# A change to a kernel

A Trainium2 kernel in raw Bass. Each change is traced through the code before it is run; then its result is given, and at the end why.

## The inputs

From the reference program:

~~~python
D_MODEL = 1024
BATCH = 1
SEQ = 256
DEPTH = 1
D_MIX = 1024
HG_HEADS = 4
HG_KDIM = 128
HG_VDIM = 128
HG_WIDTH = HG_HEADS * HG_VDIM
HG_CHUNK = 64
SW_HEADS = 4
SW_HDIM = 64
SW_WIDTH = SW_HEADS * SW_HDIM
SW_PATTERNS = ((128, 1), (512, 4), (2048, 16))
SW_BLOCK = 128
RK_HEADS = 4
RK_HDIM = 64
RK_WIDTH = RK_HEADS * RK_HDIM
RK_DECAY_LORA = 64
RK_AAA_LORA = 64
RK_MV_LORA = 32
RK_GATE_LORA = 128
RK_GN_EPS = 64e-5
HG_IN = 4 * HG_WIDTH
SW_IN = 3 * SW_WIDTH
RK_IN = 3 * RK_WIDTH + RK_DECAY_LORA + RK_AAA_LORA + RK_GATE_LORA
N_IN = HG_IN + SW_IN + RK_IN
D_FF = 2816
CONV_W = 3
PLE_DIM = 256
NORM_EPS = 1e-6
MEM_LEN = 256
EPS = 1e-6
NEG_INF = -1e30
CONV_WIDTH = 512
CONV_KERNEL = 31
NSA_HEADS = 8
HEAD_DIM = 64
NSA_WIDTH = NSA_HEADS * HEAD_DIM
NSA_KV_GROUPS = 2
HEADS_PER_GROUP = NSA_HEADS // NSA_KV_GROUPS
KV_WIDTH = NSA_KV_GROUPS * HEAD_DIM
MIX_WIDTH = CONV_WIDTH + NSA_WIDTH
ROT_DIM = HEAD_DIM // 4
ROPE_THETA = 500000.0
CMP_BLOCK = 32
CMP_STRIDE = 16
def setup_inputs(seed=0):
    out = dict(first_inputs(seed))
    for name, value in second_inputs(seed + 1).items():
        if name != "x":
            out[name + "_2"] = value
    return out
def setup_inputs(seed=0):
    import zlib
    import numpy as np
    out = dict(_drawn_inputs(seed))
    spreads = {}
    factors = {'norm_mix_g': 3.71,
     'norm_ffn_g': 4.109,
     'norm_ple_g': 8.0,
     'final_norm_g': 2.787,
     'hgrn_gnorm_g': 7.196,
     'rwkv_w2': 8.0,
     'rwkv_a0': 4.623,
     'rwkv_a2': 5.119,
     'rwkv_k_k': 6.656,
     'rwkv_k_a': 4.307,
     'rwkv_ln_w': 8.0,
     'rwkv_ln_b': 8.0,
     'ffn_conv_b': 4.439,
     'mix_norm_g_2': 5.917,
     'conv_dw_b_2': 3.35,
     'conv_ln_g_2': 6.249,
     'conv_ln_b_2': 7.512,
     'cmp_pos_2': 8.0,
     'cmp_b1_2': 8.0,
     'cmp_b2_2': 8.0,
     'mem_q_norm_g_2': 8.0,
     'mem_kv_norm_g_2': 8.0,
     'peer_norm_g_2': 8.0,
     'peer_w_q_2': 4.173,
     'peer_sub_keys_2': 4.145,
     'peer_u_2': 4.582,
     'peer_v_2': 4.157,
     'final_norm_g_2': 2.823}
    for name, (base, spread) in spreads.items():
        noise = np.random.default_rng([zlib.crc32(name.encode()), seed]).standard_normal(out[name].shape)
        drawn = base * np.exp(spread * noise) if base else spread * noise
        out[name] = jnp.asarray(drawn.astype(out[name].dtype))
    for name, factor in factors.items():
        out[name] = (out[name] * factor).astype(out[name].dtype)
    return out
~~~

## The kernel

This version passes the check below. Parts that the changes do not touch are left out, as marked.

~~~python
import concourse.bass as bass
import numpy as np
from concourse import mybir
from contextlib import ExitStack
F32 = mybir.dt.float32
F32R = mybir.dt.float32r
I32 = mybir.dt.int32
U32 = mybir.dt.uint32
ALU = mybir.AluOpType
ACT = mybir.ActivationFunctionType
AX = mybir.AxisListType
P = 128
T = 256
TT = T // P
D = 1024
KD = D // P
CW = 512
UNIT = 1024
UNITS = 4
EPS = 1e-6
NEG = -1e30
HG_H, HG_K, HG_C = 4, 128, 64
RK_H, RK_N, RK_C = 4, 64, 64
# ... lines 24 to 29 left out
CONV_K, CONV_T = 31, 4
CONV_PE = 20
NSA_H, NSA_G, NSA_D = 8, 2, 64
# ... lines 33 to 41 left out
EARLY = EARLY_SELECT + EARLY_GATES
# ... lines 43 to 50 left out
BY_HALVES = ((0, 0), (0, 1), (1, 0), (1, 1), (0, 2), (0, 3), (1, 2), (1, 3))
# ... lines 52 to 55 left out
STREAM = {}
# ... lines 57 to 60 left out
    STREAM[_name] = (_at, _count)
# ... lines 62 to 64 left out
    plan, at = {}, 0
# ... lines 66 to 80 left out
    first = []
    for level in range(LEVELS):
        b = 2 << level
        left, right = i % b < b // 2, i % b >= b // 2
# ... lines 85 to 108 left out
        self.sem, self.chained, self.n, self.steps, self.known = sem, chained, 0, [], {}
        self.strand, self.last = "main", {"main": 0}
    def now(self):
        return (self.sem, self.last[self.strand])
    def wait(self, *needs):
        for need in needs:
            if need is None or need[1] <= 0:
                continue
            sem, value = need
            if self.known.get(id(sem), 0) < value:
                self.known[id(sem)] = value
                self.steps.append(lambda e, sem=sem, value=value: e.wait_ge(sem, value))
    def do(self, f, *needs, own=None):
        self.wait(*needs)
        if self.chained if own is None else own:
            self.wait(self.now())
        self.n += 1
        self.last[self.strand] = self.n
        self.steps.append(lambda e: f(e).then_inc(self.sem, 1))
        return self.now()
    def quiet(self, f, *needs):
        self.wait(*needs)
        self.steps.append(f)
# ... lines 132 to 136 left out
        self.pairs, self.free, self.strand = pairs, [()] * (2 * len(pairs)), "main"
        self.turn = {"main": 0}
        self.range = {"main": (4, 4)}
    def take(self, n=1):
        lo, count = self.range[self.strand]
        turn = self.turn[self.strand]
        if n == 2 and turn % 2:
            turn += 1
        at = lo + turn % count
        self.turn[self.strand] = turn + n
        needs = [x for b in range(at, at + n) for x in self.free[b]]
        return at, self.pairs[at // 2][:, at % 2 * 512:(at % 2 + n) * 512], needs
    def release(self, at, n, *tokens):
        for b in range(at, at + n):
            self.free[b] = tokens
def build(nc, stream, cols, rows, consts0, consts1, consts2, x, mem, positions, small_w, cmp_w1, cmp_w2, peer_keys, p_t, out):
    ctx = ExitStack()
    with ctx:
        def sb(name, shape, dt=F32):
            return ctx.enter_context(nc.sbuf_tensor(name, shape, dt))
        def sem(name):
            return ctx.enter_context(nc.semaphore(name))
        raw = [sb(f"raw{i}", [P, UNIT]) for i in range(UNITS)]
        w_hi = [sb(f"w_hi{i}", [P, UNIT], F32R) for i in range(2)]
        w_lo = [sb(f"w_lo{i}", [P, UNIT], F32R) for i in range(2)]
        x_hi, x_lo = sb("x_hi", [P, KD, T], F32R), sb("x_lo", [P, KD, T], F32R)
# ... lines 163 to 171 left out
        ps_chunk = [ctx.enter_context(nc.psum_tensor(f"ps_chunk{i}", [P, 1024], F32)) for i in range(2)]
        ps_misc = ctx.enter_context(nc.psum_tensor("ps_misc", [P, 4, 512], F32))
        misc = ps_misc[:, :, :].rearrange("p b n -> p (b n)")
        banks = Banks([ps_chunk[0][:, :], ps_chunk[1][:, :], misc[:, 0:1024], misc[:, 1024:2048]])
        s_w = [sem(f"s_w{i}") for i in range(UNITS)]
        s_hi1, s_hi = sem("s_hi1"), sem("s_hi")
        s_lo1, s_lo = sem("s_lo1"), sem("s_lo")
        s_use1, s_use = sem("s_use1"), sem("s_use")
        s_ev = sem("s_ev")
# ... lines 181 to 187 left out
        def c(name, i=0, n=1):
            return col[:, COLS[name][0] + i:COLS[name][0] + i + n]
# ... lines 190 to 212 left out
        chunk_at = [0]
# ... lines 214 to 218 left out
        def mm(out, lhsT, rhs, start=True, stop=True):
            return lambda e: e.matmul(out, lhsT, rhs, start=start, stop=stop, skip_group_check=True)
# ... lines 221 to 293 left out
        def over_chunks(lane, first, count, body):
            def run(e):
# ... lines 296 to 299 left out
                pairs = (end - n) // 2
# ... lines 301 to 310 left out
        def split_hi(e, q, n, width=CW):
            e.wait_ge(s_w[q], n * 16 + 16)
            for part, used_up, made in ((0, s_use1, s_hi1), (1, s_use, s_hi)):
                if not isinstance(n, int) or UNITS * n + q >= 2:
                    e.wait_ge(used_up, n * UNITS + (q - 1))
                s = slice(part * CW, part * CW + width)
                e.activation(w_hi[q % 2][:, s], raw[q][:, s], ACT.Copy).then_inc(made, 1)
        def split_lo(e, q, n, parts=(0, 1), width=CW):
            for part, high, made in [((0, s_hi1, s_lo1), (1, s_hi, s_lo))[i] for i in parts]:
                e.wait_ge(high, n * UNITS + (q + 1))
                s = slice(part * CW, part * CW + width)
                e.tensor_tensor(w_lo[q % 2][:, s], raw[q][:, s], w_hi[q % 2][:, s].bitcast(F32),
                                ALU.subtract).then_inc(made, 1)
        halves_of_unit = ((0, s_lo1, s_use1), (1, s_lo, s_use))
        split_ahead = [1]
        def split_chunks(first, count, act_hooks=(), dve_hooks=(), more=0, ahead=2):
            begin = split_ahead[0]
            split_ahead[0] = ahead
            for lane, split, hooks in ((act, split_hi, act_hooks), (dve, split_lo, dve_hooks)):
# ... lines 330 to 340 left out
                def run(e, body=body, split=split, hooks=hooks):
                    body(e, first, 0, False, begin)
                    n, end = first + 1, first + count + min(more, 1)
                    pairs = (end - n) // 2
# ... lines 345 to 358 left out
                    else:
                        for hook in hooks:
                            if hook:
                                hook(e, (n - 1) % 2, n - 1)
                        for q in range(1, ahead):
                            split(e, q, n)
# ... lines 365 to 401 stand in the diff
                        last.then_inc(used_up, 1)
            over_chunks(pe, first, count, body)
            return first, count
        s_eva = sem("s_eva")
        out_of_dense, half_out_of_dense = [0], [0]
        def woven_split(u):
            if not split_up_to[0] == u < dense_end[0]:
                return
            split_up_to[0] += 1
            width = widths.get(u // UNITS, CW)
# ... lines 412 to 418 stand in the diff
            def run(e):
                e.wait_ge(made, u + 1)
                if token_major:
# ... lines 422 to 451 stand in the diff
                for b in ((0, 1) if token_major and q == UNITS - 1 else (q // 2,) if not token_major and q % 2 else ()):
                    def run(e, b=b):
                        e.wait_ge(s_use, u + 1)
                        s = slice(b * CW, b * CW + width)
                        e.activation(evac(n)[:, s], ps_chunk[n % pairs][:, s],
                                     func(n)).then_inc((s_eva, s_ev)[b], 1)
                    act.quiet(run)
                    if b == 0:
                        half_out_of_dense[0] = n + 1
# ... lines 461 to 467 stand in the diff
                        products(u, part, some)
                        if (part, some) == (0, 0):
                            woven_split(u + 1)
                        yield
                evacuate(u)
                if u % UNITS == UNITS - 1:
                    out_of_dense[0] = chunk_at[0] = u // UNITS + 1
        split_up_to, dense_end, dense_number = [0], [UNITS * STREAM["w_out"][0] + 1], {}
        def dense_again(first, end):
            split_up_to[0], dense_end[0] = UNITS * first + split_ahead[0], UNITS * end + 1
            split_ahead[0] = 1
            pool.wait((s_lo1, split_up_to[0]))
        def evacuated(n, *lanes):
# ... lines 481 to 483 left out
            for lane in lanes:
                lane.wait((s_ev, n))
        def half_evacuated(n, *lanes):
# ... lines 487 to 489 left out
            for lane in lanes:
                lane.wait((s_eva, dense_number[n - 1]))
        def copy_hook(first, dst):
            def hook(e, slot, m):
                e.wait_ge(s_use, m * UNITS + UNITS)
                at = m - first
                e.activation(dst(at) if isinstance(at, int) else dst(bass.ds(at, 1)), ps_chunk[slot][:, :],
                             ACT.Copy).then_inc(s_ev, 1)
# ... lines 498 to 500 left out
        PART, BIAS, ROOT, INV = 0, 4, 6, 8
        diagonal = picks[:, 0, :].rearrange("p (t n) -> p t n", t=TT)
        s_part, s_sum = sem("s_part"), sem("s_sum_h")
# ... lines 504 to 509 left out
        def inverse_root(squared, bias, *needs, scale=1.0 / D):
            made = []
            for t in range(TT):
                root = act.do(lambda e, t=t: e.activation(ss[:, ROOT + t:ROOT + t + 1], ss[:, 2 + t:3 + t], ACT.Sqrt,
                                                          scale=scale, bias=bias(t)), squared[t], *needs, own=False)
                dve.do(lambda e, t=t: e.reciprocal(ss[:, INV + t:INV + t + 1], ss[:, ROOT + t:ROOT + t + 1]), root)
                made.append(dve.do(lambda e, t=t: e.tensor_scalar(diagonal[:, t, :], ident, ss[:, INV + t:INV + t + 1],
                                                                  None, ALU.mult)))
            return made
        def keep_warm(n):
            at, ps, free = banks.take()
            pe.wait(*free)
            for _ in range(n):
# ... lines 523 to 538 stand in the diff
            for i, s in enumerate(srcs):
                done = pe.do(lambda e, i=i, s=s: e.transpose(ps[0:rows_out, i * P:(i + 1) * P], s, ident),
                             *needs, *free)
            tokens = evac(ps[0:rows_out, 0:len(srcs) * P], done)
# ... lines 543 to 563 stand in the diff
                if lane is act:
                    return (act.do(lambda e: e.activation(dst, ps, ACT.Copy), done),)
                return (dve.do(lambda e: e.tensor_copy(dst, ps), done),)
            return evac
        def softmax(products, heads, length, scale, add, mult, gate, weights, needs, stats):
# ... lines 569 to 583 left out
            if mult is None and length >= P:
                v = dve.do(lambda e: e.tensor_scalar(top, top, -1.0, None, ALU.mult))
                yield
                for hd in range(heads):
                    a = act.do(lambda e, hd=hd: e.activation(weights[:, hd, :], weights[:, hd, :], ACT.Exp,
                                                             bias=top[:, hd:hd + 1], accum_out=den[:, hd:hd + 1]),
                               v, own=False)
# ... lines 591 to 602 left out
            dve.do(lambda e: e.reciprocal(den, den))
            if gate is not None:
                dve.do(lambda e: e.tensor_tensor(den, den, gate, ALU.mult))
# ... lines 606 to 611 stand in the diff
                if m == first:
                    e.wait_ge(s_use, m * UNITS + UNITS)
                    e.tensor_tensor(h[:, :, 0:CW], h[:, :, 0:CW],
                                    ps_chunk[slot][:, :].rearrange("p (t n) -> p t n", t=TT), ALU.add).then_inc(s_ev, 1)
# ... lines 616 to 623 stand in the diff
                e.sem_inc(s_ev, 1)
            def first_squares(e, slot, m):
                if m == first:
                    e.wait_ge(s_ev, first + 1)
                    for t in range(TT):
                        e.activation(xn[:, t, 0:CW], h[:, t, 0:CW], ACT.Square,
                                     accum_out=ss[:, PART + t:PART + t + 1]).then_inc(s_part, 1)
                    e.activation(ss[:, 15:16], c("one"), ACT.Sqrt)
            split_chunks(first, count, act_hooks=(None, first_squares), dve_hooks=(add,))
# ... lines 633 to 638 stand in the diff
                e.wait_ge(s_use, first * UNITS + 6)
                e.tensor_tensor(h[:, :, 0:CW], h[:, :, 0:CW],
                                ps_chunk[first % 2][:, :].rearrange("p (t n) -> p t n", t=TT), ALU.add).then_inc(s_ev, 1)
            def first_squares(e):
                e.wait_ge(s_ev, first + 1)
                for t in range(TT):
                    e.activation(xn[:, t, 0:CW], h[:, t, 0:CW], ACT.Square,
                                 accum_out=ss[:, PART + t:PART + t + 1]).then_inc(s_part, 1)
                e.activation(ss[:, 15:16], c("one"), ACT.Sqrt)
# ... lines 648 to 655 stand in the diff
                e.sem_inc(s_ev, 1)
# ... lines 657 to 678 stand in the diff
        added_by = {}
        def half_of_x(src, half, t):
            def evac(ps, done):
                hi, lo = (a[:, 4 * half:4 * half + 4, t * P:(t + 1) * P] for a in (x_hi, x_lo))
                ps = ps.rearrange("p (k n) -> p k n", n=P)
                a = act.do(lambda e: e.activation(hi, ps, ACT.Copy), done, own=False)
                return (dve.do(lambda e: e.tensor_tensor(lo, ps, hi.bitcast(F32), ALU.subtract), a, own=False),)
            return turn([src[:, t, k * P:(k + 1) * P] for k in range(4)], [dve.now()], evac)
        def normed_x(gain, added, *bias_made, warm=12):
# ... lines 688 to 694 stand in the diff
        strict, inclusive, head_ones = masks[:, 7, :], masks[:, 8, :], masks[:, 9, :]
        restart = k1[:, 10 * P:10 * P + D]
        sw_held = k1[:, 10 * P + D:10 * P + D + 512].rearrange("p (t n) -> p t n", t=TT)
# ... lines 698 to 704 left out
        keep_warm(18)
        prepare_root()
        squared = [square(t, slice(0, D), 2 + t, have_x[t]) for t in range(TT)]
# ... lines 708 to 719 stand in the diff
        zi, zg = (Z[:, n, :].rearrange("p (t n) -> p t n", t=TT) for n in (5, 6))
        zv = Z[:, 7, :].rearrange("p (t n) -> p t n", t=TT)
        base = used[0]
        def hgrn():
            K, LF, B, KL = cut(D), cut(D), cut(D), cut(D)
# ... lines 725 to 742 left out
            for level in range(-1, LEVELS):
                if level < 0:
                    q_l, k_l, mask, v = zq, K, masks[:, 6, :], dve.now()
                else:
                    b = 2 << level
                    view = lambda a, b=b: a.rearrange("p (m b) -> p m b", b=b)
                    left = lambda a, b=b, view=view: view(a)[:, :, 0:b // 2]
# ... lines 750 to 776 left out
            last = view(B)[:, :, HG_C - 1:HG_C]
# ... lines 778 to 871 left out
        def rwkv():
# ... lines 873 to 876 left out
            U, RH = picks[:, 2, :], cut(T)
# ... lines 878 to 1109 left out
        def memory_tokens():
# ... lines 1111 to 1119 left out
            v = dve.do(lambda e: e.tensor_scalar(h[:, 0, :], h[:, 0, :], ss[:, 4:5], None, ALU.mult))
            a = act.do(lambda e: e.activation(h[:, 1, :], h[:, 1, :], ACT.Copy, scale=ss[:, 5:6]), a)
            yield
# ... lines 1123 to 1130 stand in the diff
        kv = nc.dram_tensor("memory_kv", [4, P, UNIT], F32, kind="Internal").ap()
        s_kv = [sem(f"s_kv{slot}") for slot in range(2)]
        tokens_turned, first_chunks_read = [], []
# ... lines 1134 to 1140 stand in the diff
            yield from dense(*STREAM["w_in token"], True, lambda n: Z[:, n, :])
            yield
            while not (tokens_turned and first_chunks_read):
                yield "early"
            k_first, v_first = STREAM["mem_k"][0], STREAM["mem_v"][0]
            for first, token_major in ((k_first, False), (v_first, True)):
                for n in (first, first + 1):
                    act.wait(*first_chunks_read, *[(s_kv[n % 2], 16)] * (n > k_first + 1))
                    yield from dense(n, 1, token_major, lambda n: Z[:, n % 2, :], *tokens_turned)
                    act.quiet(lambda e, n=n: e.dma_start(kv[n - k_first], Z[:, n % 2, :]).then_inc(s_kv[n % 2], 16),
# ... lines 1151 to 1154 left out
        weave(MIXERS_ORDER, dense=(0, 2, dense_chunks()), rwkv=(4, 4, rwkv()), hgrn=(2, 2, hgrn_and_windows()),
              memory=(0, 2, memory_tokens()))
        act.wait((s_kv[0], 32), (s_kv[1], 32))
        dve.wait((s_lo1, dense_end[0]))
        fence()
        x_again = load("x_again", h[:, :, :], x.rearrange("(t p) n -> p t n", p=P))
        plain = lambda k: c("one")
# ... lines 1162 to 1166 left out
        def ffn(added):
            phase("ffn", ("GT_hi", [P, NF, T], F32R), ("GT_lo", [P, NF, T], F32R), ("arena", [P, 8192], F32))
            GT_hi, GT_lo = places["GT_hi"], places["GT_lo"]
            UC = cut(2, 4, T)
# ... lines 1171 to 1174 left out
            s_tap, s_sum, s_gv, s_gt = (sem(n) for n in ("s_tap", "s_sum", "s_gv", "s_gt"))
            def newest_tap(e, slot, m):
                i = m - first
                e.wait_ge(s_use, m * UNITS + UNITS)
                if not isinstance(i, int) or i > 1:
                    e.wait_ge(s_gv, i - 1)
                for piece in range(4):
                    at = i * 16 + (tap0 + 4 * piece)
                    last = e.activation(UC[:, slot, piece, :], ps_chunk[slot][:, piece * T:(piece + 1) * T],
# ... lines 1184 to 1227 left out
            PL = cut(2 * T)
# ... lines 1229 to 1231 left out
            for k in range(2):
                piece = PL[:, k * T:(k + 1) * T]
# ... lines 1234 to 1239 left out
        def ffn_down(GT_hi, GT_lo, s_gl, first, count, into_p):
            pe.wait(into_p, *[x for b in range(4, 8) for x in banks.free[b]])
            places["ple"] = cut(2 * D)
            def rows_of(e, u, x, k, out, begin, end):
                for half, made, used_up in halves_of_unit:
                    e.wait_ge(made, UNITS * first + u + 1)
                    for t in range(TT):
                        last = product3(e, out(t, half), [a[:, k, t * P:(t + 1) * P] for a in x],
                                        [w[u % 2][:, half * CW:(half + 1) * CW] for w in (w_hi, w_lo)], begin, end)
                    last.then_inc(used_up, 1)
# ... lines 1250 to 1259 left out
            pe.wait((s_ev, first))
            pe.steps.append(down)
            act.wait((s_use, UNITS * first + 2))
# ... lines 1263 to 1266 left out
            def half_sum(t, half):
                cols = slice(half * CW, (half + 1) * CW)
                return dve.do(lambda e: e.tensor_tensor(h[:, t, cols], h[:, t, cols], ps_chunk[t][:, cols], ALU.add),
                              own=False)
            dve.wait((s_use1, UNITS * (first + count)))
            half_sums = [half_sum(t, 0) for t in range(TT)]
            squared = [square(t, slice(0, CW), PART + t, half_sums[t]) for t in range(TT)]
            dve.wait((s_use, UNITS * (first + count)))
            half_sums = [half_sum(t, 1) for t in range(TT)]
            dve.quiet(lambda e: e.sem_inc(s_ev, count), half_sums[-1])
            bias_made = dve.do(lambda e: e.tensor_scalar(ss[:, BIAS:BIAS + TT], ss[:, PART:PART + TT], 1.0 / D, EPS,
# ... lines 1278 to 1283 left out
        def ple_and_norm(added):
            ple = places["ple"].rearrange("p (t n) -> p t n", t=TT)
            gate = cut(TT, D)
# ... lines 1287 to 1301 stand in the diff
                e.sem_inc(s_ev, 1)
                e.activation(ss[:, 15:16], c("one"), ACT.Sqrt)
            def gated_sum(e, slot, m):
                at = m - first
                cols = halves[at]
                if at == 0:
                    e.wait_ge(s_ev, first + 1)
# ... lines 1309 to 1325 left out
            def first_squares(e, slot, m):
                if m == first:
                    cols = halves[0]
                    for src, made, at, over in ((h, s_ple_sum, PART, gate), (xn, s_gain, 10, ple)):
                        for t in range(TT):
                            e.wait_ge(made[t], 1)
                            e.activation(over[:, t, cols], src[:, t, cols], ACT.Square,
                                         accum_out=ss[:, at + t:at + t + 1]).then_inc(s_square, 1)
            s_ple, s_gate, s_square, s_bias = (sem(n) for n in ("s_ple", "s_gate", "s_square", "s_bias"))
            s_ple_sum, s_gain = ([sem(f"s_{n}{t}") for t in range(TT)] for n in ("ple_sum", "gain"))
            dve.wait(have_gain)
            split_chunks(first, count, act_hooks=(hook, first_squares), dve_hooks=(gated_sum,))
            squared = []
# ... lines 1339 to 1356 left out
        squared = ple_and_norm(added)
        def mixers_2():
# ... lines 1359 to 1372 left out
            x_parts, normed_ends = {}, []
# ... lines 1374 to 1393 left out
        def conv_module(Z2, first, x_parts):
            pad = CONV_K - 1
            U = cut(CONV_T, T + pad)
# ... lines 1397 to 1440 left out
            def taps_by_dve():
                for j in range(CONV_PE, CONV_K):
                    for k in range(CONV_T):
# ... lines 1444 to 1446 left out
                        tap, src = taps[:, k, j:j + 1], U[:, k, j:j + T]
# ... lines 1448 to 1461 left out
            def layer_norm(ready):
                YT, SQ = (xn[:, i, :].rearrange("p (t n) -> p t n", t=TT) for i in range(2))
# ... lines 1464 to 1480 left out
                SF = SQ.rearrange("p t n -> p (t n)")
                for b in range(2):
                    def evac(ps, done, b=b):
                        for i in range(2):
                            k = 2 * b + i
                            last = act.do(lambda e, k=k, i=i: e.activation(
                                SF[:, k * T:(k + 1) * T], ps[:, i * T:(i + 1) * T], ACT.Silu, scale=c("conv_ln_g_2", k),
# ... lines 1488 to 1494 stand in the diff
            return taps_by_pe(), taps_by_dve()
        def nsa(Z2, first, causal, seen, seen_add, inv, pos_raw, cmpw1, cmpw2, begin, x_parts):
# ... lines 1497 to 1517 left out
            made = {}
# ... lines 1519 to 1529 left out
            def rope(x, count, four):
# ... lines 1531 to 1533 left out
                dve.wait(made["angles"])
# ... lines 1535 to 1538 left out
            def queries():
# ... lines 1540 to 1544 left out
                two_pi, high = 2 * np.pi, 6.28125
# ... lines 1546 to 1587 left out
                    def evac(ps, done, m=m):
                        ps = ps.rearrange("p (m t) -> p m t", t=T)
                        act.do(lambda e: e.activation(XK[0:64, m:m + 2, :], ps[0:64, :, :], ACT.Copy), done)
                        return (act.do(lambda e: e.activation(XK[64:128, m:m + 2, 0:T - 1], ps[64:128, :, 1:T], ACT.Copy)),)
# ... lines 1592 to 1753 left out
        def peer_select(added, *ends):
# ... lines 1755 to 1764 left out
            AU, BASE = cut(2, T), cut(2, T)
# ... lines 1766 to 1865 left out
        early = nc.dram_tensor("early_rows", [EARLY, P, T], F32, kind="Internal").ap()
# ... lines 1867 to 1997 left out
        def peer_experts():
# ... lines 1999 to 2109 left out
            for half, done in ((0, s_use1), (1, s_use)):
                dve.wait((done, u0 + 2 * rest + 2))
                added = [dve.do(lambda e, t=t, half=half: e.tensor_tensor(
# ... lines 2113 to 2136 left out
        for lane in work:
# ... lines 2138 to 2174 left out
    parts = {}
# ... lines 2176 to 2187 left out
    for n, units in (("q", feature_units), ("k", feature_units), ("v", token_units), ("o", token_units)):
# ... lines 2189 to 2192 left out
    for name, (first, count) in STREAM.items():
# ... lines 2194 to 2205 left out
        at, n = COLS[name]
        cols[:, at:at + n] = value
    tiles = lambda v: v.reshape(-1, P).T
    for name, (at, n) in COLS.items():
# ... lines 2210 to 2221 left out
    for name, (at, n) in ROWS_1.items():
# ... lines 2223 to 2247 left out
~~~

## The check

Each version is built for the chip and then run in the instruction-level simulator with its race detector on. The run must end, and the outputs must be finite and agree with the reference within bounds. A version can fail by a data race, a semaphore race, a deadlock, NaN or inf, wrong values, a read of memory that it has not written, or a refusal by the build. The simulator fills memory that was never written with NaN and refuses most reads of bytes that still belong to an earlier tile. The race detector takes semaphore waits and drains, with what follows from them, as order. Queue order serves between TensorE's matmuls and transposes, except in the row-tile case below; on another engine it does not order a compute instruction's write after an earlier compute instruction's read, whatever the distance. It also counts as data races, when nothing orders them, two engines on one PSUM bank and 32-partition quadrant, reads included; two matmuls from different row tiles of one tiling mode into one bank and quadrant; and two Pool instructions in which different Q7 cores both read or both write the same 16 partitions, the cores being counted from each operand's start partition. A wait on an engine's compute instruction covers its earlier compute instructions. Most reads of SBUF or PSUM bytes last written under another tensor's name are refused, padding included.

## Change 1, to the kernel above

~~~diff
--- before.py
+++ after.py
@@ -365,37 +365,82 @@
                 lane.wait((s_ev, first))
                 lane.steps.append(run)
             chunk_at[0] = first + count
-        def product3(e, o, stationary, moving, start, stop):
-            for i, (a, b) in enumerate(((0, 0), (1, 0), (0, 1))):
+        def product3(e, o, stationary, moving, start, stop, low_x=None):
+            for i, (a, b) in enumerate(((0, 0), (1, 0), (0, 1)) if low_x is None else ((0, 0), (0, 1), (1, 0))):
+                if i == 2 and low_x is not None:
+                    e.wait_ge(*low_x)
                 last = e.matmul(o, stationary[a], moving[b], start=start and i == 0, stop=stop and i == 2,
+                                skip_group_check=True)
+            return last
+        def high_x(e, o, w, k, start):
+            for i, a in enumerate(w):
+                e.matmul(o, a[:, k * P:(k + 1) * P], x_hi[:, k, :], start=start and i == 0, stop=False,
+                         skip_group_check=True)
+        def low_x(e, o, w, tiles, made):
+            for k in tiles:
+                e.wait_ge(*made[k][1])
+                last = e.matmul(o, w[0][:, k * P:(k + 1) * P], x_lo[:, k, :], start=False, stop=k == KD - 1,
                                 skip_group_check=True)
             return last
         def room(e, n):
             if not isinstance(n, int) or n > 1:
                 e.wait_ge(s_ev, n - 1)
+        s_tile, tiles_made = sem("s_tile"), [0]
         def multiply(name, token_major, by_k=()):
             first, count = STREAM[name]
-            def made_x(e, n, k):
-                if isinstance(n, int) and n == first and by_k and k % 2 == 0:
-                    for sem, value in by_k[k // 2]:
-                        e.wait_ge(sem, value)
+            if token_major:
+                tiles_made[0] += 1
+            def first_two(e, slot, n):
+                units = [(ps_chunk[slot][:, q * T:(q + 1) * T], (w_hi[q], w_lo[q])) for q in range(2)]
+                for k in range(KD):
+                    e.wait_ge(*by_k[k][0])
+                    for q, (o, w) in enumerate(units):
+                        if k % 4 == 0:
+                            e.wait_ge(halves_of_unit[k // 4][1], n * UNITS + (q + 1))
+                        high_x(e, o, w, k, k == 0 and q == 0)
+                for o, w in units:
+                    for part, _, used_up in halves_of_unit:
+                        low_x(e, o, w, range(4 * part, 4 * part + 4), by_k).then_inc(used_up, 1)
+            def last_unit(e, slot, n):
+                q = UNITS - 1
+                w = (w_hi[q % 2], w_lo[q % 2])
+                for t in range(TT):
+                    for part, made, used_up in halves_of_unit:
+                        k = 2 * q + part
+                        if t == 0:
+                            e.wait_ge(made, n * UNITS + (q + 1))
+                        last = product3(e, ps_chunk[slot][:, t * CW:(t + 1) * CW],
+                                        [x[:, k, t * P:(t + 1) * P] for x in (x_hi, x_lo)],
+                                        [a[:, part * CW:(part + 1) * CW] for a in w], False, k == KD - 1)
+                        if t == TT - 1:
+                            last.then_inc(used_up, 1)
+                    if t == 0:
+                        last.then_inc(s_tile, 1)
             def body(e, slot, n, half):
                 room(e, n)
+                fresh = isinstance(n, int) and n == first and by_k
                 for q in range(UNITS):
+                    if fresh and not token_major and q < 2:
+                        if q == 0:
+                            first_two(e, slot, n)
+                        continue
+                    if token_major and n == first + count - 1 and q == UNITS - 1:
+                        last_unit(e, slot, n)
+                        continue
                     w = (w_hi[q % 2], w_lo[q % 2])
                     for part, made, used_up in halves_of_unit:
                         e.wait_ge(made, n * UNITS + (q + 1))
                         if token_major:
                             k = 2 * q + part
-                            made_x(e, n, k)
+                            if fresh:
+                                e.wait_ge(*by_k[k][0])
                             for t in range(TT):
                                 last = product3(e, ps_chunk[slot][:, t * CW:(t + 1) * CW],
                                                 [x[:, k, t * P:(t + 1) * P] for x in (x_hi, x_lo)],
-                                                [a[:, part * CW:(part + 1) * CW] for a in w], k == 0, k == KD - 1)
+                                                [a[:, part * CW:(part + 1) * CW] for a in w], k == 0, k == KD - 1,
+                                                by_k[k][1] if fresh else None)
                         else:
                             for k in range(4 * part, 4 * part + 4):
-                                if q == 0:
-                                    made_x(e, n, k)
                                 last = product3(e, ps_chunk[slot][:, q * T:(q + 1) * T],
                                                 [a[:, k * P:(k + 1) * P] for a in w],
                                                 [x[:, k, :] for x in (x_hi, x_lo)], k == 0, k == KD - 1)
@@ -412,7 +457,7 @@
             act.quiet(lambda e: split_hi(e, u % UNITS, u // UNITS, width))
             pool.quiet(lambda e: split_lo(e, u % UNITS, u // UNITS, (0,), width))
             dve.quiet(lambda e: split_lo(e, u % UNITS, u // UNITS, (1,), width))
-        def woven_products(u, n, q, part, some, token_major, ps, left, x_made):
+        def woven_products(u, n, q, part, some, token_major, ps, left, x_made=None, tile_end=False):
             width = widths.get(n, CW)
             w = (w_hi[u % 2], w_lo[u % 2])
             _, made, used_up = halves_of_unit[part]
@@ -422,30 +467,47 @@
                     if q == 0 and part == 0 and n:
                         e.wait_ge(*left[some])
                     k = 2 * q + part
-                    for need in x_made(k):
-                        e.wait_ge(*need)
+                    if x_made:
+                        e.wait_ge(*x_made[k][0])
                     last = product3(e, ps[:, some * CW:some * CW + width],
                                     [x[:, k, some * P:(some + 1) * P] for x in (x_hi, x_lo)],
-                                    [a[:, part * CW:part * CW + width] for a in w], k == 0, k == KD - 1)
+                                    [a[:, part * CW:part * CW + width] for a in w], k == 0, k == KD - 1,
+                                    x_made[k][1] if x_made else None)
                 else:
                     if q % 2 == 0 and part == 0 and some == 0 and n:
                         e.wait_ge(*left[q // 2])
                     for k in range(4 * part + 2 * some, 4 * part + 2 * some + 2):
-                        for need in x_made(k):
-                            e.wait_ge(*need)
                         last = product3(e, ps[:, q * T:(q + 1) * T],
                                         [a[:, k * P:(k + 1) * P] for a in w],
                                         [x[:, k, :] for x in (x_hi, x_lo)], k == 0, k == KD - 1)
                 if some:
                     last.then_inc(used_up, 1)
+                elif tile_end:
+                    last.then_inc(s_tile, 1)
             pe.quiet(run)
+        def woven_first_two(u, ps, left, by_k, i):
+            units = [(ps[:, q * T:(q + 1) * T], (w_hi[q], w_lo[q])) for q in range(2)]
+            def high(e):
+                if i == 0 and u:
+                    e.wait_ge(*left)
+                for k in (2 * i, 2 * i + 1):
+                    e.wait_ge(*by_k[k][0])
+                    for q, (o, w) in enumerate(units):
+                        if k % 4 == 0:
+                            e.wait_ge(halves_of_unit[k // 4][1], u + q + 1)
+                        high_x(e, o, w, k, k == 0 and q == 0)
+            def low(e):
+                o, w = units[i // 2 - 2]
+                part = i % 2
+                low_x(e, o, w, range(4 * part, 4 * part + 4), by_k).then_inc(halves_of_unit[part][2], 1)
+            pe.quiet(high if i < 4 else low)
         def dense(first, count, token_major, evac, *needs, by_k=(), pairs=1, func=lambda n: ACT.Copy):
+            def left_by(n):
+                return ((s_ev, n - 1),) * 2 if pairs == 2 else ((s_eva, dense_number[n - 1]) if n - 1 in dense_number else (s_ev, n), (s_ev, n))
             def products(u, part, some):
                 n, q = divmod(u, UNITS)
-                left = ((s_ev, n - 1),) * 2 if pairs == 2 else ((s_eva, dense_number[n - 1]) if n - 1 in dense_number else (s_ev, n), (s_ev, n))
-                fresh = by_k and (n == first if token_major else u == first * UNITS)
-                woven_products(u, n, q, part, some, token_major, ps_chunk[n % pairs], left,
-                               lambda k: by_k[k // 2] if fresh and k % 2 == 0 else ())
+                woven_products(u, n, q, part, some, token_major, ps_chunk[n % pairs], left_by(n),
+                               by_k if token_major and n == first else None)
             def evacuate(u):
                 n, q = divmod(u, UNITS)
                 width = widths.get(n, CW)
@@ -461,7 +523,18 @@
             pe.wait(*needs)
             for n in range(first, first + count):
                 dense_number[n] = len(dense_number) + 1
-            for u in range(first * UNITS, (first + count) * UNITS):
+            units = range(first * UNITS, (first + count) * UNITS)
+            if by_k and not token_major:
+                woven_split(units[0])
+                woven_split(units[1])
+                for i in range(8):
+                    woven_first_two(units[0], ps_chunk[first % pairs], left_by(first)[0], by_k, i)
+                    if i == 4:
+                        woven_split(units[2])
+                    yield
+                evacuate(units[1])
+                units = units[2:]
+            for u in units:
                 woven_split(u)
                 for part in range(2):
                     for some in range(2):
@@ -523,16 +596,20 @@
                 pe.quiet(mm(ps[:, 0:P], ident, ident))
             banks.release(at, 1)
         half_bias = lambda t: ss[:, BIAS + t:BIAS + t + 1]
-        def scaled_x(src, gain, diagonals, between=None):
+        def scaled_x(src, gain, diagonals):
+            taken = [banks.take() for _ in range(KD // 2)]
+            turned = [None] * len(taken)
+            for t in range(TT):
+                for b, (_, ps, free) in enumerate(taken):
+                    for i, k in enumerate((b, b + len(taken))):
+                        turned[b] = pe.do(mm(ps[:, (2 * i + t) * P:(2 * i + t + 1) * P], src[:, t, k * P:(k + 1) * P],
+                                             diagonal[:, t, :]), diagonals[t], *free)
             by_k = []
-            for b in range(KD // 2):
-                at, ps, free = banks.take()
-                for i, (k, t) in enumerate(((k, t) for k in (2 * b, 2 * b + 1) for t in range(TT))):
-                    done = pe.do(mm(ps[:, i * P:(i + 1) * P], src[:, t, k * P:(k + 1) * P], diagonal[:, t, :]),
-                                 diagonals[t], *free)
-                tokens = into_x(ps, 2 * b, gain, [done])
-                banks.release(at, 1, *tokens)
-                by_k.append(tokens)
+            for k in range(KD):
+                i, b = divmod(k, len(taken))
+                by_k += into_x(taken[b][1][:, i * T:(i + 1) * T], k, gain, [turned[b]] + [by_k[k - len(taken)][1] for _ in range(i)])
+            for b, (at, _, _) in enumerate(taken):
+                banks.release(at, 1, by_k[b + len(taken)][1])
             return by_k
         def turn(srcs, needs, evac, rows_out=P, banks_n=1):
             at, ps, free = banks.take(banks_n)
@@ -543,21 +620,20 @@
             banks.release(at, banks_n, *tokens)
             return tokens
         def into_x(src, k, gain, needs):
-            for i in range(src.shape[1] // T):
-                piece = src[:, i * T:(i + 1) * T]
-                act.do(lambda e, i=i, piece=piece: e.activation(x_hi[:, k + i, :], piece, ACT.Copy, scale=gain(k + i)),
-                       *needs, own=False)
-            for i in range(src.shape[1] // T):
-                piece = src[:, i * T:(i + 1) * T]
-                v = dve.do(lambda e, i=i, piece=piece: e.scalar_tensor_tensor(
-                    out=x_lo[:, k + i, :], in0=piece, scalar=gain(k + i), in1=x_hi[:, k + i, :].bitcast(F32),
-                    op0=ALU.mult, op1=ALU.subtract), act.now(), own=False)
-            return (v,)
+            pieces = [src[:, i * T:(i + 1) * T] for i in range(src.shape[1] // T)]
+            high = [act.do(lambda e, i=i, piece=piece: e.activation(x_hi[:, k + i, :], piece, ACT.Copy, scale=gain(k + i)),
+                           *needs, own=False) for i, piece in enumerate(pieces)]
+            return [(high[i], dve.do(lambda e, i=i, piece=piece: e.scalar_tensor_tensor(
+                out=x_lo[:, k + i, :], in0=piece, scalar=gain(k + i), in1=x_hi[:, k + i, :].bitcast(F32),
+                op0=ALU.mult, op1=ALU.subtract), high[-1], own=False)) for i, piece in enumerate(pieces)]
         def feature_major(src, gain, needs, k0=0, tiles=KD):
             by_k = []
             for b in range(tiles // 2):
                 pieces = [src[:, t, k * P:(k + 1) * P] for k in (2 * b, 2 * b + 1) for t in range(TT)]
-                by_k.append(turn(pieces, needs, lambda ps, done, b=b: into_x(ps, k0 + 2 * b, gain, [done])))
+                def evac(ps, done, b=b):
+                    by_k.extend(into_x(ps, k0 + 2 * b, gain, [done]))
+                    return (by_k[-1][1],)
+                turn(pieces, needs, evac)
             return by_k
         def copy_evac(lane, dst):
             def evac(ps, done):
@@ -606,6 +682,7 @@
             return dve.do(lambda e: e.tensor_tensor(weights, weights, wide(den), ALU.mult))
         def add_projection(name, by_k=()):
             first, count = multiply(name, True, by_k)
+            tile = tiles_made[0]
             parts, sums = parts_made[0], sums_made[0]
             parts_made[0], sums_made[0] = parts + TT, sums + TT
             def add(e, slot, m):
@@ -616,8 +693,8 @@
                     return
                 e.wait_ge(s_part, parts + TT)
                 e.tensor_scalar(ss[:, BIAS:BIAS + TT], ss[:, PART:PART + TT], 1.0 / D, EPS, ALU.mult, ALU.add)
-                e.wait_ge(s_use, m * UNITS + UNITS)
                 for t in range(TT):
+                    e.wait_ge(*((s_tile, tile), (s_use, m * UNITS + UNITS))[t])
                     e.tensor_tensor(h[:, t, CW:D], h[:, t, CW:D], ps_chunk[slot][:, t * CW:(t + 1) * CW],
                                     ALU.add).then_inc(s_sum, 1)
                 e.wait_ge(s_sum, sums + TT)
@@ -633,6 +710,8 @@
             return [(s_sum, sums + t + 1) for t in range(TT)]
         def woven_projection(name, x_parts, *needs):
             first, _ = STREAM[name]
+            tiles_made[0] += 1
+            tile = tiles_made[0]
             parts, sums = parts_made[0], sums_made[0]
             parts_made[0], sums_made[0] = parts + TT, sums + TT
             def first_half(e):
@@ -648,8 +727,8 @@
             def second_half(e):
                 e.wait_ge(s_part, parts + TT)
                 e.tensor_scalar(ss[:, BIAS:BIAS + TT], ss[:, PART:PART + TT], 1.0 / D, EPS, ALU.mult, ALU.add)
-                e.wait_ge(s_use, first * UNITS + 2 * UNITS)
                 for t in range(TT):
+                    e.wait_ge(*((s_tile, tile), (s_use, first * UNITS + 2 * UNITS))[t])
                     e.tensor_tensor(h[:, t, CW:D], h[:, t, CW:D], ps_chunk[(first + 1) % 2][:, t * CW:(t + 1) * CW],
                                     ALU.add).then_inc(s_sum, 1)
                 e.wait_ge(s_sum, sums + TT)
@@ -657,22 +736,23 @@
             for i, (chunk, q) in enumerate(BY_HALVES):
                 u, n = first * UNITS + i, first + chunk
                 woven_split(u)
-                for part in range(2):
-                    for some in range(2):
-                        if chunk == 0:
-                            yield
-                            while (q // 2, some) not in x_parts:
-                                yield "early"
-                            pe.wait(*x_parts[q // 2, some])
-                        woven_products(u, n, q, part, some, True, ps_chunk[n % 2], ((s_ev, n - 1),) * 2, lambda k: ())
-                        if (part, some) == (0, 0):
-                            woven_split(u + 1)
-                        if i == 6 and (part, some) == (0, 1):
-                            dve.wait(*needs)
-                            dve.quiet(first_half)
-                        if i == 6 and (part, some) == (1, 1):
-                            act.quiet(first_squares)
+                last = i == len(BY_HALVES) - 1
+                for part, some in ((0, 0), (1, 0), (0, 1), (1, 1)) if last else ((0, 0), (0, 1), (1, 0), (1, 1)):
+                    if chunk == 0:
                         yield
+                        while (q // 2, some) not in x_parts:
+                            yield "early"
+                        pe.wait(*x_parts[q // 2, some])
+                    woven_products(u, n, q, part, some, True, ps_chunk[n % 2], ((s_ev, n - 1),) * 2,
+                                   tile_end=last and part == 1)
+                    if (part, some) == (0, 0):
+                        woven_split(u + 1)
+                    if i == 6 and (part, some) == (0, 1):
+                        dve.wait(*needs)
+                        dve.quiet(first_half)
+                    if i == 6 and (part, some) == (1, 1):
+                        act.quiet(first_squares)
+                    yield
             dve.quiet(second_half)
             out_of_dense[0] = chunk_at[0] = first + 2
             added_by[name] = [(s_sum, sums + t + 1) for t in range(TT)]
@@ -688,7 +768,13 @@
             keep_warm(warm)
             dve.wait(*added)
             squared = [square(t, slice(CW, D), 2 + t, added[t]) for t in range(TT)]
-            return scaled_x(h, gain, inverse_root(squared, half_bias, *bias_made))
+            diagonals = inverse_root(squared, half_bias, *bias_made)
+            if split_ahead[0] == 1:
+                dve.wait((s_lo1, UNITS * chunk_at[0] + 1))
+                for lane, split in ((act, split_hi), (dve, split_lo)):
+                    lane.quiet(lambda e, split=split, n=chunk_at[0]: split(e, 1, n))
+                split_ahead[0] = 2
+            return scaled_x(h, gain, diagonals)
         Z = cut(8, 1024)
         k1 = cut(consts1.shape[1])
         masks = k1[:, 0:10 * P].rearrange("p (m n) -> p m n", m=10)
@@ -708,12 +794,13 @@
         diagonals = inverse_root(squared, lambda t: c("eps"))
         pe.wait(*have_x)
         for lane, parts in ((act, None), (pool, (0,)), (dve, (1,))):
-            lane.quiet((lambda e: split_hi(e, 0, 0)) if parts is None else (lambda e, parts=parts: split_lo(e, 0, 0, parts)))
-        split_up_to[0] = 1
+            for q in range(2):
+                lane.quiet((lambda e, q=q: split_hi(e, q, 0)) if parts is None else
+                           (lambda e, q=q, parts=parts: split_lo(e, q, 0, parts)))
+        split_up_to[0] = 2
         turned = scaled_x(h, lambda k: c("norm_mix_g", k), diagonals)
         have_tokens = load("memory", h[:, :, :], mem.rearrange("(t p) n -> p t n", p=P), pe.now())
         turned_last = turned[-1]
-        pe.wait(*turned[-1])
         zc = Z[:, 0:2, :].rearrange("p c (k t) -> p (c k) t", t=T)
         zq, zf = Z[:, 2, :], Z[:, 3, :]
         zb = Z[:, 4, :].rearrange("p (k t) -> p k t", t=T)
@@ -1123,8 +1210,8 @@
             yield from evacuated(8, pe, act, dve)
             for b in range(KD // 2):
                 pieces = [h[:, t, k * P:(k + 1) * P] for k in (2 * b, 2 * b + 1) for t in range(TT)]
-                tokens = turn(pieces, [v, a], lambda ps, done, b=b: into_x(
-                    ps, 2 * b, lambda k: c("mem_kv_norm_g_2", k), [done]))
+                tokens = turn(pieces, [v, a], lambda ps, done, b=b: (into_x(
+                    ps, 2 * b, lambda k: c("mem_kv_norm_g_2", k), [done])[-1][1],))
                 if b == KD // 2 - 1:
                     tokens_turned.extend(tokens)
                 yield
@@ -1134,7 +1221,7 @@
         def dense_chunks():
             later = {8: lambda: load("k1", lora, small_w), 12: lambda: load("k1", k1, consts1),
                      20: lambda: load("rows", row[:, :], rows[0:1, :].broadcast_to([P, D]))}
-            for i, _ in enumerate(dense(*STREAM["w_in feature"], False, lambda n: Z[:, n, :])):
+            for i, _ in enumerate(dense(*STREAM["w_in feature"], False, lambda n: Z[:, n, :], by_k=turned)):
                 if i in later:
                     loaded[i] = later[i]()
                 yield
@@ -1287,15 +1374,17 @@
             have_gain = load("gain", row[:, :], rows[1:2, :].broadcast_to([P, D]))
             t = normed_x(lambda k: c("norm_ple_g", k), added[:TT], *added[TT:], warm=20)
             first, count = multiply("ple_gate", True, t)
+            tile = tiles_made[0]
             halves = [slice(0, CW), slice(CW, D)]
             def hook(e, slot, m):
-                e.wait_ge(s_use, m * UNITS + UNITS)
                 at = m - first
                 if at == 0:
+                    e.wait_ge(s_use, m * UNITS + UNITS)
                     e.activation(gate[:, :, halves[0]], ps_chunk[slot][:, :].rearrange("p (t n) -> p t n", t=TT),
                                  ACT.Sigmoid).then_inc(s_ev, 1)
                     return
                 for t in range(TT):
+                    e.wait_ge(*((s_tile, tile), (s_use, m * UNITS + UNITS))[t])
                     e.activation(gate[:, t, halves[1]], ps_chunk[slot][:, t * CW:(t + 1) * CW],
                                  ACT.Sigmoid).then_inc(s_gate, 1)
                 e.wait_ge(s_gate, TT)
@@ -1488,7 +1577,7 @@
                                 bias=c("conv_ln_b_2", k)), done, own=False)
                         return (last,)
                     turn([YT[:, t, k * P:(k + 1) * P] for k in (2 * b, 2 * b + 1) for t in range(TT)], [v], evac)
-                made_x = into_x(SF, 0, plain, [act.now()])
+                made_x = (into_x(SF, 0, plain, [act.now()])[-1][1],)
                 for t in range(TT):
                     x_parts[0, t] = made_x
                 yield
~~~

### Trace

1. The diff in order.
 - `product3` gains `low_x`: term order and one wait.
 - `high_x`, `low_x`, `first_two` and `last_unit` are new TensorE loops over `w_hi/w_lo[0..1]`, `x_hi`, `x_lo` and `ps_chunk[slot]`.
 - `s_tile` and `tiles_made` are new.
 - `woven_products` takes `x_made` and `tile_end`; `woven_first_two` is new; `dense` handles units 0 and 1 together when feature-major with `by_k`.
 - `scaled_x` takes four banks at once, and `between` goes.
 - `into_x` returns (high, low) tokens per tile; `feature_major`, memory and conv follow.
 - `add_projection`, `woven_projection` and the ple hook wait on `s_tile` for tile 0.
 - `normed_x` may split unit 1 early.
 - The start splits units 0 and 1, `pe.wait(*turned[-1])` goes, and `dense_chunks` passes `by_k=turned`.

2. `into_x`. For two pieces (k, k+1), ACT writes both `x_hi` tiles, then DVE waits `high[-1]` and writes both `x_lo`. Can ACT and DVE meet in one PSUM bank? DVE starts only after the last ACT read of the call. `feature_major` releases on `by_k[-1][1]`, the last DVE read. Memory and conv take `[-1][1]`, the token formerly returned. Closed.

3. `scaled_x`. With range (4,4) the four takes give banks 4 to 7. Bank b holds tiles b and b+4: columns `(2*i+t)*128`, so tile b in 0:256 and tile b+4 in 256:512. `turned[b]` ends as the token of t=1, i=1, the last matmul there. ACT for k=4 waits `turned[0]` and `by_k[0][1]`, the DVE read of the same bank; DVE for k=4 waits ACT k=4. For k=0..3 each bank sees ACT, then DVE. Two engines never share a bank. Release uses `by_k[b+4][1]`, which follows every reader of bank b. Every `mm` has start=True and accumulates nothing, so cleared bits do no harm.

4. Is `diagonal` or `x_hi` overwritten under TensorE? DVE low for k=7 waits ACT, which waits `turned[3]`, TensorE's last read of `diagonal`. The `x_hi` write waits a TensorE token later than all earlier products. Ordered. A caller inside a strand with only two banks would receive a bank twice; the calls in `mixers_2` are left out. The two printed calls, at the start and in `normed_x`, cannot be shown otherwise from printed lines.

5. Accumulation bits in `first_two`. Units 0 and 1 write columns 0:256 and 256:512 of one 2 KiB bank. The Trainium skill's PSUM page says a starting matmul clears the whole bank's bits on the quadrants it writes, so two groups open in one bank and quadrant may not both start. Here `start` is `k == 0 and q == 0`, then `and i == 0`: exactly one starting matmul, issued first. Unit 1's first product finds clear bits and overwrites; its second, w_lo by x_hi, adds. Unit 2 starts in the other bank. The low pass adds w_hi by x_lo with start=False. Three terms per k, as before. The woven form has the same start at i=0.

6. Weights and x in that pass. At k=0 it waits `s_lo1 >= 4n+1` and `4n+2`; at k=4, `s_lo` likewise. Each k waits `by_k[k][0]` before `x_hi`, and `low_x` waits `made[k][1]`. Use increments come as unit 0 part 0, part 1, unit 1 part 0, part 1: `s_use1` and `s_use` each reach 4n+2. Can unit 1's split depend on unit 0's use? `split_hi` for q=1 waits `used_up >= 4n`, the previous chunk. No cycle.

7. Woven order. Initial splits cover q=0,1 with `split_up_to[0] = 2`, so `woven_split(0)` and `(1)` return. High calls are i=0..3 with k pairs (0,1) to (6,7); i=4,5 are unit 0's low halves; i=6,7 unit 1's. At i=4 `woven_split(2)` is queued: ACT part 1 waits `s_use >= 1`, which TensorE gives only at i=5, after a `yield`. Does another strand put a TensorE op waiting on later ACT work into that gap? No chunk has left the dense stream yet. The printed part of `memory_tokens` reaches TensorE only after `evacuated(8, pe, act, dve)`. `hgrn` reads `zq`, made by dense evacuation. The start of `rwkv` is left out. TensorE's own i=5 waits only on DVE tokens queued before the weave. No cycle is shown, though this gap is a real exposure.

8. After i=7, `evacuate(units[1])` waits `s_use >= 2` and reads bank 0; unit 0 never evacuated anything. Unit 2's `woven_split` returns since `split_up_to` is 3, and unit 3's waits for use 2, already queued. Yields are 8 for the two units, equal to 2*4, so `later` at 8, 12, 20 keeps its places. For first = 0, `if i == 0 and u` skips the room wait.

9. Removed `pe.wait(*turned[-1])`. The dense feature pass waits every high and low token, so the following token pass reads finished x. Banks 4 to 7 carry their own release tokens. The memory load over `h` waits `pe.now()`, after the last product reading `h`. `turned_last` is now a pair of tokens; its use is left out, and starred use remains valid.

10. `product3` with `low_x`: token-major stationary is (x_hi, x_lo), so (0,0),(0,1) use x_hi and (1,0) uses x_lo after the wait. Stop is still at i=2. The sum is the same.

11. `last_unit`: q=3, k=6,7. Order is t=0 k=6,7, then `s_tile` on the last, then t=1 k=6,7 with `s_use1` and `s_use`. Start is False, with groups already open, one per bank. DVE or ACT reads columns 0:512 of the slot after `s_tile` while TensorE writes 512:1024, the other bank. TensorE has no further write to bank 0 before `s_ev`. Matmuls complete in program order by the TensorE page, so the token covers k=6 too.

12. Does `n == first + count - 1` meet a loop register? The old code already needed n equal to `first` as an int. With 512-column chunks of D=1024, w_out and ple_gate have two; one remains after the first, `(end - n) // 2` is 0 under the printed pattern, and it runs inline. The loop lines of `over_chunks` are left out. Each token-major multiply adds one to `tiles_made` and one to `s_tile`.

13. `woven_projection`, i=7: order (0,0),(1,0),(0,1),(1,1). Each run waits its own `made`; (1,0) has tile_end and increments `s_tile`; (0,1) and (1,1) increment use. Total use is `first*4+8`, as waited at t=1. Hooks at i=6 are untouched.

14. `normed_x` with `split_ahead` 1: unit 4n is split already. DVE waits `s_lo1 >= 4n+1`, ordering Pool's increments before its own. ACT waits use 4n, then writes `w_hi[1]`; DVE fills `w_lo[1]`, giving 4n+2. The next `split_chunks` begins at 2, or `dense_again` sets `4*first+2`. A `dense_again` called before `normed_x` would double the split; those calls are left out. After `woven_projection`, `chunk_at` is first+2, which matches.

15. Weighing. No printed line gives a fault. The riskiest new accesses are unit 1's accumulation beside open unit 0, closed by `k == 0 and q == 0`, and the early tile read, closed by `last.then_inc(s_tile, 1)` with separate banks. The residual risks are hidden callers and the gap of step 7, which would deadlock. The forecast is a pass.

Verdict before the run: it passes the check (chance of passing: 80 in 100).

### Result

The version passed the check. It also gave the right result on a Trainium2 chip.

## Why change 1 passed

A near version failed with a semaphore race:

~~~text
SemaphoreRace: DVE (I-8071) increments semaphore 106:s_lo1 from 161 to 162 and is not ordered after SP (I-68)'s wait for it >= 161, which can be met by Pool (I-11961) (incremented it to 161) and also by this update: on hardware the wait may pass after either.
~~~

From that version to this one:

~~~diff
--- before.py
+++ after.py
@@ -771,4 +771,5 @@
             diagonals = inverse_root(squared, half_bias, *bias_made)
             if split_ahead[0] == 1:
+                dve.wait((s_lo1, UNITS * chunk_at[0] + 1))
                 for lane, split in ((act, split_hi), (dve, split_lo)):
                     lane.quiet(lambda e, split=split, n=chunk_at[0]: split(e, 1, n))
~~~

The most exposed place is the added split in `normed_x`. Unit 4n is already assigned by `woven_split`, where Pool increments `s_lo1` for part 0 (`pool.quiet(... (0,) ...)`). The new code makes DVE increment the same semaphore for unit 4n+1, through `split_lo(e, 1, n)`. Its inner wait is on `s_hi1`, which ACT raises, and `split_hi` for q=1 waits for `s_w[1]` and for use 4n. Neither orders DVE after Pool's update.

The near version lacks only `dve.wait((s_lo1, UNITS * chunk_at[0] + 1))`. Its message fits n=40: Pool's update reaches 161 = 4*40+1, DVE's reaches 162, and SP waits for >= 161. Without order, either update could meet that wait, so SP could pass before Pool's share was done. SP (I-68) is likely guarding reuse of a raw buffer; its line is left out. With the wait, DVE adds its increment only after 161 stands, so Pool's update alone meets SP's wait.

The deciding rule comes from the message: an update by another engine must not be able to meet a wait meant for an earlier one.

The other delicate place, two feature units open in one PSUM bank, holds by `k == 0 and q == 0`. That rule is the PSUM page's: a starting matmul clears the bits of the whole bank on the quadrants it writes.

The trace in hindsight. Step 14 holds the deciding line: DVE waits for 4n+1, "ordering Pool's increments before its own". It did not say that SP's wait is what the order protects, and the last step ranked this access below PSUM accumulation and the early tile read. Step 5 closed the accumulation correctly.



Steps 4, 7, 9, 12 and 14 leaned on left-out lines: hidden callers of `scaled_x`, the start of `rwkv`, the use of `turned_last`, the loop in `over_chunks`, and the calls of `dense_again`. The pass settles for the simulator that the gap at i=4 does not deadlock and that no hidden call splits a unit twice. The separate chip run gave the right result.

To carry over. When a change makes a second engine increment a semaphore that another engine also increments, check that its increment is ordered after the other's last increment or after every wait for that value, since a third engine may be waiting on exactly that value.
